# A change to a kernel

A Trainium2 kernel in Tile for eight cores. Each change is traced through the code before it is run; then its result is given, and at the end why.

## The reference

~~~python
import jax, jax.numpy as jnp
from jax import lax
import numpy as np
D_MODEL = 1024
BATCH = 1
SEQ = 256
DEPTH = 2
D_CONF = 512
CONF_KERNEL = 31
D_SHORT = 512
SHORT_KERNEL = 3
D_FF_DENSE = 2816
N_EXPERTS = 8
TOP_K = 2
D_FF_EXPERT = 3584
RMS_EPS = 1e-6
LN_EPS = 1e-5
IN_COLS = 2 * D_CONF + 3 * D_SHORT + 2 * D_MODEL
kernel_name = "hybrid_conformer_shortconv_moe_trunk"
def rmsnorm(x, g):
    xf = x.astype(jnp.float32)
    y = xf * lax.rsqrt(jnp.mean(xf * xf, axis=-1, keepdims=True) + RMS_EPS)
    return (y * g.astype(jnp.float32)).astype(x.dtype)
def layernorm(x, g, b):
    xf = x.astype(jnp.float32)
    mu = jnp.mean(xf, axis=-1, keepdims=True)
    var = jnp.mean(jnp.square(xf - mu), axis=-1, keepdims=True)
    y = (xf - mu) * lax.rsqrt(var + LN_EPS)
    return (y * g.astype(jnp.float32) + b.astype(jnp.float32)).astype(x.dtype)
def causal_dwconv(x, w):
    k, c = w.shape
    return lax.conv_general_dilated(
        x, w[:, None, :].astype(x.dtype), window_strides=(1,), padding=[(k - 1, 0)],
        dimension_numbers=("NWC", "WIO", "NWC"), feature_group_count=c)
def token_mixer(h, w_in, conv_a, conv_a_bias, ln_a_g, ln_a_b, w_a, conv_b, w_b, w_o):
    z = h @ w_in
    splits = np.cumsum([D_CONF, D_CONF, D_SHORT, D_SHORT, D_SHORT, D_MODEL]).tolist()
    a_val, a_gate, s_b, s_c, s_x, g_a, g_b = jnp.split(z, splits, axis=-1)
    a = a_val * jax.nn.sigmoid(a_gate)
    a = causal_dwconv(a, conv_a) + conv_a_bias
    a = jax.nn.silu(layernorm(a, ln_a_g, ln_a_b))
    y_a = a @ w_a
    u = causal_dwconv(s_c * s_x, conv_b)
    y_b = (s_b * u) @ w_b
    merged = jax.nn.sigmoid(g_a) * y_a + jax.nn.sigmoid(g_b) * y_b
    return merged @ w_o
def swiglu(h, w1, w3, w2):
    return (jax.nn.silu(h @ w1) * (h @ w3)) @ w2
def moe_ffn(h, router, we1, we3, we2):
    logits = (h @ router).astype(jnp.float32)
    top_vals, top_idx = lax.top_k(logits, TOP_K)
    top_w = jax.nn.softmax(top_vals, axis=-1)
    combine = jnp.sum(jax.nn.one_hot(top_idx, N_EXPERTS, dtype=jnp.float32) * top_w[..., None], axis=-2)
    combine = combine.astype(h.dtype)
    out = jnp.zeros_like(h)
    for e in range(N_EXPERTS):
        out = out + combine[..., e:e + 1] * swiglu(h, we1[e], we3[e], we2[e])
    return out
def setup_float32(seed: int = 0) -> dict:
    key = jax.random.key(0)
    keys = iter(jax.random.split(key, 64))
    nrm = lambda shape, scale: jax.random.normal(next(keys), shape, jnp.float32) * scale
    gain = lambda n: 1.0 + nrm((n,), 0.02)
    inp = {"x": nrm((BATCH, SEQ, D_MODEL), 1.0)}
    for l in range(DEPTH):
        p = f"l{l}_"
        inp[p + "norm1"] = gain(D_MODEL)
        inp[p + "w_in"] = nrm((D_MODEL, IN_COLS), D_MODEL ** -0.5)
        inp[p + "conv_a"] = nrm((CONF_KERNEL, D_CONF), CONF_KERNEL ** -0.5)
        inp[p + "conv_a_bias"] = nrm((D_CONF,), 0.02)
        inp[p + "ln_a_g"] = gain(D_CONF)
        inp[p + "ln_a_b"] = nrm((D_CONF,), 0.02)
        inp[p + "w_a"] = nrm((D_CONF, D_MODEL), D_CONF ** -0.5)
        inp[p + "conv_b"] = nrm((SHORT_KERNEL, D_SHORT), SHORT_KERNEL ** -0.5)
        inp[p + "w_b"] = nrm((D_SHORT, D_MODEL), D_SHORT ** -0.5)
        inp[p + "w_o"] = nrm((D_MODEL, D_MODEL), D_MODEL ** -0.5)
        inp[p + "norm2"] = gain(D_MODEL)
        if l % 2 == 0:
            inp[p + "ffn_w1"] = nrm((D_MODEL, D_FF_DENSE), D_MODEL ** -0.5)
            inp[p + "ffn_w3"] = nrm((D_MODEL, D_FF_DENSE), D_MODEL ** -0.5)
            inp[p + "ffn_w2"] = nrm((D_FF_DENSE, D_MODEL), D_FF_DENSE ** -0.5)
        else:
            inp[p + "router"] = nrm((D_MODEL, N_EXPERTS), D_MODEL ** -0.5)
            inp[p + "moe_w1"] = nrm((N_EXPERTS, D_MODEL, D_FF_EXPERT), D_MODEL ** -0.5)
            inp[p + "moe_w3"] = nrm((N_EXPERTS, D_MODEL, D_FF_EXPERT), D_MODEL ** -0.5)
            inp[p + "moe_w2"] = nrm((N_EXPERTS, D_FF_EXPERT, D_MODEL), D_FF_EXPERT ** -0.5)
    inp["final_norm"] = gain(D_MODEL)
    return inp
def reference_float32(x,
              l0_norm1, l0_w_in, l0_conv_a, l0_conv_a_bias, l0_ln_a_g, l0_ln_a_b, l0_w_a, l0_conv_b, l0_w_b, l0_w_o,
              l0_norm2, l0_ffn_w1, l0_ffn_w3, l0_ffn_w2,
              l1_norm1, l1_w_in, l1_conv_a, l1_conv_a_bias, l1_ln_a_g, l1_ln_a_b, l1_w_a, l1_conv_b, l1_w_b, l1_w_o,
              l1_norm2, l1_router, l1_moe_w1, l1_moe_w3, l1_moe_w2,
              final_norm):
    mixer_params = [
        (l0_w_in, l0_conv_a, l0_conv_a_bias, l0_ln_a_g, l0_ln_a_b, l0_w_a, l0_conv_b, l0_w_b, l0_w_o),
        (l1_w_in, l1_conv_a, l1_conv_a_bias, l1_ln_a_g, l1_ln_a_b, l1_w_a, l1_conv_b, l1_w_b, l1_w_o),
    ]
    norm1 = [l0_norm1, l1_norm1]
    norm2 = [l0_norm2, l1_norm2]
    dense_params = [(l0_ffn_w1, l0_ffn_w3, l0_ffn_w2)]
    moe_params = [(l1_router, l1_moe_w1, l1_moe_w3, l1_moe_w2)]
    for layer in range(DEPTH):
        x = x + token_mixer(rmsnorm(x, norm1[layer]), *mixer_params[layer])
        h = rmsnorm(x, norm2[layer])
        if layer % 2 == 0:
            x = x + swiglu(h, *dense_params[layer // 2])
        else:
            x = x + moe_ffn(h, *moe_params[layer // 2])
    return rmsnorm(x, final_norm)
_drawn_inputs = setup_float32
def setup_float32(seed=0):
    import zlib
    import numpy as np
    out = dict(_drawn_inputs(seed))
    spreads = {}
    factors = {'l0_ln_a_g': 4.146,
     'l0_ln_a_b': 10.0,
     'l1_conv_a_bias': 4.214,
     'l1_ln_a_g': 13.762,
     'l1_ln_a_b': 64.0,
     'final_norm': 21.239,
     'l0_norm2': 4.213,
     'l1_norm2': 4.19,
     'l1_norm1': 2.965}
    for name, (base, spread) in spreads.items():
        noise = np.random.default_rng([zlib.crc32(name.encode()), seed]).standard_normal(out[name].shape)
        drawn = base * np.exp(spread * noise) if base else spread * noise
        out[name] = __import__('jax').numpy.asarray(drawn.astype(out[name].dtype))
    for name, factor in factors.items():
        out[name] = (out[name] * factor).astype(out[name].dtype)
    return out
def setup_inputs():
    return {k: jnp.asarray(v).astype(jnp.bfloat16) for k, v in setup_float32(0).items()}
def reference(**inputs):
    out = reference_float32(**{k: v.astype(jnp.float32) for k, v in inputs.items()})
    return jax.tree.map(lambda v: v.astype(jnp.bfloat16), out)
~~~

## The kernel

This version passes the check below. Lines that stand in the diff are not repeated here, as marked.

~~~python
import concourse.bass as bass
import concourse.tile as tile
from concourse import mybir
from concourse.masks import make_identity
BF = mybir.dt.bfloat16
F32 = mybir.dt.float32
AL = mybir.AluOpType
AF = mybir.ActivationFunctionType
AX = mybir.AxisListType
G8 = [list(range(8))]
EIGHT = ("core_a", "core_b", "hbm")
def input_shard_spec():
    s = {}
    for l in (0, 1):
        p = f"l{l}_"
        s[p + "conv_a"] = (None, EIGHT)
        s[p + "conv_a_bias"] = (EIGHT,)
        s[p + "conv_b"] = (None, EIGHT)
        s[p + "w_a"] = (None, EIGHT)
        s[p + "w_b"] = (None, EIGHT)
        s[p + "w_o"] = (None, EIGHT)
        s[p + "norm2"] = (EIGHT,)
    s["l1_norm1"] = (EIGHT,)
    s["l0_ffn_w1"] = (None, EIGHT)
    s["l0_ffn_w3"] = (None, EIGHT)
    s["l0_ffn_w2"] = (EIGHT, None)
    s["l1_router"] = (EIGHT, None)
    s["l1_moe_w1"] = (None, None, EIGHT)
    s["l1_moe_w3"] = (None, None, EIGHT)
    s["l1_moe_w2"] = (None, EIGHT, None)
    s["final_norm"] = (EIGHT,)
    return s
def kernel(tc, ins, outs):
    nc = tc.nc
    ins = {k: v[tuple(slice(None) for _ in v.shape)] for k, v in ins.items()}
    out = outs[0]
    pid = nc.sync.partition_id()
    V, S, P, T = nc.vector, nc.scalar, nc.gpsimd, nc.tensor
    import contextlib
# ... lines 40 to 62 stand in the diff
        def one_row(r, ap, eng):
            eng.dma_start(out=rows[r:r + 1, :], in_=ap.unsqueeze(0))
        def conv_rows(l, eng):
            ca = ins[f"l{l}_conv_a"]
            cb = ins[f"l{l}_conv_b"]
            b = 11 + 16 * l
            eng.dma_start(out=rows[b:b + 15, :], in_=ca[0:30, :].rearrange("(j t) c -> j (t c)", t=2))
            eng.dma_start(out=rows[b + 15:b + 16, 0:64], in_=ca[30:31, :])
            b = 43 + 2 * l
            eng.dma_start(out=rows[b:b + 1, :], in_=cb[0:2, :].flatten().unsqueeze(0))
# ... lines 73 to 101 stand in the diff
            one_row(r, ins[n], S)
# ... lines 103 to 110 stand in the diff
            S.dma_start(out=cbias[l][:], in_=ins[f"l{l}_conv_a_bias"].unsqueeze(0))
        fnb = sb("fnb", [128, 128])
        S.dma_start(out=fnb[:], in_=ins["final_norm"].partition_broadcast(128))
        rt_b = sb("rt_b", [128, 8])
        S.dma_start(out=rt_b[:], in_=ins["l1_router"])
        for l in (0,):
            load_plain(f"wa{l}", f"l{l}_w_a", 4, 128, f"wa{l}")
            load_plain(f"wb{l}", f"l{l}_w_b", 4, 128, f"wb{l}")
# ... lines 119 to 132 stand in the diff
        V.tensor_copy(out=idb[:], in_=idf[:])
        id2 = sb("id2", [128, 64])
        V.tensor_copy(out=id2[0:64, :], in_=idf[0:64, 0:64])
        V.tensor_copy(out=id2[64:128, :], in_=idf[64:128, 64:128])
        onesf = sb("onesf", [128, 128], F32)
        V.memset(onesf[:], 1.0)
        onesb = sb("onesb", [1, 128])
        V.memset(onesb[:], 1.0)
# ... lines 141 to 146 stand in the diff
        def do_cols():
            pc = psm([128, 47], BF)
            T.transpose(pc[:], rows[:], idb[0:47, 0:47])
# ... lines 150 to 157 stand in the diff
            b = 43 + 2 * l
            V.scalar_tensor_tensor(out=wdB[l][:], in0=id2[:].unsqueeze(1).to_broadcast([128, 2, 64]), scalar=1.0,
# ... lines 160 to 183 stand in the diff
            d = wk("diag", [128, 128], F32)
            V.tensor_scalar(out=d[:], in0=idf[:], scalar1=r_ap, scalar2=None, op0=AL.mult)
            p = psm([128, 128])
            T.matmul(p[:], lhsT=onesf[:], rhs=d[:], start=True, stop=True)
            b = wk("bc", [128, 128], F32)
            S.activation(out=b[:], in_=p[:], func=AF.Copy)
            return b
        xres = sb("xres", [128, 256], F32)
# ... lines 192 to 216 stand in the diff
            w1_, w2_ = W[f"win1_{l}"], W[f"win2_{l}"]
            x, bc = xT[h], bcd[h]
            zp = pz.tile([128, 4, 128], F32, name=f"z{l}{h}", tag="z")
            tk = psm([128, 3, 64])
            for k in range(8):
                T.matmul(zp[:, 0], lhsT=w1_[:, k, 0:2, :].rearrange("p a b -> p (a b)"), rhs=x[:, k], start=k == 0, stop=k == 7)
            for k in range(8):
                T.matmul(zp[:, 1], lhsT=w1_[:, k, 3:5, :].rearrange("p a b -> p (a b)"), rhs=x[:, k], start=k == 0, stop=k == 7)
            for k in range(8):
                T.matmul(tk[:, 0], lhsT=x[:, k], rhs=w1_[:, k, 2, :], start=k == 0, stop=k == 7)
            o = 128 * h
            av = wk("av", [128, 128], F32)
            V.tensor_tensor(out=av[:], in0=zp[:, 0], in1=bc[:], op=AL.mult)
            th = wk("th", [64, 128], F32)
            S.activation(out=th[:], in_=av[64:128, :], func=AF.Tanh, scale=0.5)
            cs = wk("cs", [64, 128], F32)
            V.tensor_tensor(out=cs[:], in0=zp[0:64, 1], in1=bc[0:64, :], op=AL.mult)
            xs = wk("xs", [64, 128], F32)
            V.tensor_tensor(out=xs[:], in0=zp[64:128, 1], in1=bc[64:128, :], op=AL.mult)
            V.scalar_tensor_tensor(out=Ab[0:64, 30 + o:158 + o], in0=th[:], scalar=1.0, in1=av[0:64, :], op0=AL.add, op1=AL.mult)
            V.tensor_copy(out=Ab[64:128, 29 + o:157 + o], in_=Ab[0:64, 30 + o:158 + o])
            V.tensor_tensor(out=Pb[0:64, 2 + o:130 + o], in0=cs[:], in1=xs[:], op=AL.mult)
            V.tensor_copy(out=Pb[64:128, 1 + o:129 + o], in_=Pb[0:64, 2 + o:130 + o])
            T.matmul(tk[:, 1], lhsT=onesb[:], rhs=cbias[l][:], start=True, stop=False)
            for j in range(16):
                T.matmul(tk[:, 1], lhsT=Ab[:, o + 2 * j:o + 2 * j + 128], rhs=wdA[l][:, j, :], start=False, stop=j == 15)
            for j in range(2):
                T.matmul(tk[:, 2], lhsT=Pb[:, o + 2 * j:o + 2 * j + 128], rhs=wdB[l][:, j, :], start=j == 0, stop=j == 1)
            pay = wk("pay1", [128, 128])
            S.activation(out=pay[:, 0:64], in_=tk[:, 1], func=AF.Copy)
            sbz = wk("sbz", [128, 64], F32)
            V.tensor_scalar(out=sbz[:], in0=tk[:, 0], scalar1=rstd[h][:], scalar2=None, op0=AL.mult)
            V.tensor_tensor(out=pay[:, 64:128], in0=sbz[:], in1=tk[:, 2], op=AL.mult)
            e1 = gather("e1", pay, 128, h)
            for j in range(2):
                for k in range(8):
                    T.matmul(zp[:, 2 + j], lhsT=w2_[:, k, j, :], rhs=x[:, k], start=k == 0, stop=k == 7)
            zg = wk("zg", [128, 2, 128], F32)
            V.tensor_tensor(out=zg[:], in0=zp[:, 2:4], in1=bc[:].unsqueeze(1).to_broadcast([128, 2, 128]), op=AL.mult)
            tg = wk("tg", [128, 2, 128])
            S.activation(out=tg[:], in_=zg[:], func=AF.Tanh, scale=0.5)
            return e1, tg
        def st_ln(l, h, e1, tg):
            sc = wk("sc", [128, 512])
            V.tensor_copy(out=sc[:].rearrange("p (r c) -> p r c", c=64), in_=e1[:, :, 64:128])
            ptr = psm([128, 4, 128], BF)
            for j in range(4):
                T.transpose(ptr[:, j], sc[:, 128 * j:128 * j + 128], idb[:])
            sT = wk("sT", [128, 4, 128])
            V.tensor_copy(out=sT[:], in_=ptr[:])
            ar = wk("ar", [128, 512])
            S.activation(out=ar[:].rearrange("p (r c) -> p r c", c=64), in_=e1[:, :, 0:64], func=AF.Copy)
            st = wk("st", [128, 6], F32)
            V.bn_stats(out=st[:], in_=ar[:])
            mv = wk("mv", [128, 2], F32)
            V.bn_aggr(out=mv[:], in_=st[:])
            r = rstd_of(mv[:, 1:2], 1.0, 1e-5)
            an = wk("an", [128, 512])
            V.tensor_scalar(out=an[:], in0=ar[:], scalar1=mv[:, 0:1], scalar2=r[:], op0=AL.subtract, op1=AL.mult)
            V.tensor_tensor(out=an[:], in0=an[:], in1=lng[l][:], op=AL.mult)
            V.tensor_tensor(out=an[:], in0=an[:], in1=lnb[l][:], op=AL.add)
            pt2 = psm([128, 4, 128], BF)
            for j in range(4):
                T.transpose(pt2[:, j], an[:, 128 * j:128 * j + 128], idb[:])
            aT = wk("aT", [128, 4, 128])
            S.activation(out=aT[:], in_=pt2[:], func=AF.Silu)
            py = psm([128, 2, 128])
            for j in range(4):
                T.matmul(py[:, 1], lhsT=W[f"wb{l}"][:, j, :], rhs=sT[:, j], start=j == 0, stop=j == 3)
            for j in range(4):
                T.matmul(py[:, 0], lhsT=W[f"wa{l}"][:, j, :], rhs=aT[:, j], start=j == 0, stop=j == 3)
            m = wk("m12", [128, 2, 128], F32)
            V.scalar_tensor_tensor(out=m[:], in0=tg[:], scalar=1.0, in1=py[:], op0=AL.add, op1=AL.mult)
            pay = wk("pay2", [128, 128])
            V.tensor_tensor(out=pay[:], in0=m[:, 0], in1=m[:, 1], op=AL.add)
            return gather("e2", pay, 128, h)
        def hilo(pay, v, n):
            V.tensor_copy(out=pay[:, 128:128 + n], in_=v)
            V.tensor_tensor(out=pay[:, 128 + n:128 + 2 * n], in0=v, in1=pay[:, 128:128 + n], op=AL.subtract)
        def tail(h, scale, psum, gcol, logits=False):
            o = 128 * h
            xr = xres[:, o:o + 128]
            V.scalar_tensor_tensor(out=xr, in0=psum, scalar=scale, in1=xr, op0=AL.mult, op1=AL.add)
            F = 146 if logits else 130
            pay = wk(f"pay3_{F}", [128, F])
            sq = wk("sq", [128, 128], F32)
            S.activation(out=sq[:], in_=xr, func=AF.Square)
            pss = psm([128, 16])
            T.matmul(pss[:, 0:1], lhsT=sq[:], rhs=onesf[:, 0:1], start=True, stop=True)
            if logits:
# ... lines 307 to 313 stand in the diff
                hilo(pay, pss[:, 0:1], 1)
            return gather(f"e3_{F}", pay, F, h)
        def st_wo(l, h, e2, gcol, logits=False):
            p = psm([128, 128])
            for k in range(8):
                T.matmul(p[:], lhsT=W[f"wo{l}"][:, k, :], rhs=e2[:, k], start=k == 0, stop=k == 7)
            return tail(h, 0.5, p[:], gcol, logits)
        def after_e3(h, e3):
            xT[h] = e3[:, :, 0:128]
            ss = wk("ss3", [128, 1], F32)
            V.tensor_reduce(out=ss[:], in_=e3[:, :, 128:130], axis=AX.XY, op=AL.add)
            rstd[h] = rstd_of(ss[:], 1024, 1e-6)
            bcd[h] = bcast(rstd[h][:])
        def st_ffn(h, e3):
            x = e3[:, :, 0:128]
            u1 = psm([128, 3, 128])
            u3 = psm([128, 3, 128])
            for w, u in ((W["w1"], u1), (W["w3"], u3)):
                for f in range(3):
                    for k in range(8):
                        T.matmul(u[:, f], lhsT=w[:, k, f * 128:f * 128 + 128], rhs=x[:, k], start=k == 0, stop=k == 7)
            after_e3(h, e3)
            bcb = bcd[h][:].unsqueeze(1).to_broadcast([128, 3, 128])
            s1 = wk("s1", [128, 3, 128])
            s3 = wk("s3", [128, 3, 128])
            V.tensor_tensor(out=s1[:], in0=u1[:], in1=bcb, op=AL.mult)
            sg = wk("sg", [128, 3, 128])
            S.activation(out=sg[:], in_=s1[:], func=AF.Silu)
# ... lines 342 to 348 stand in the diff
                    for f in range(3):
                        T.matmul(p[:, d], lhsT=w2[:, f, (4 * q + d) * 128:(4 * q + d + 1) * 128], rhs=g[:, f], start=f == 0, stop=f == 2)
                if q == 0:
                    V.tensor_copy(out=pay[:, 0:4], in_=p[:])
                else:
                    S.activation(out=pay[:, 4:8], in_=p[:], func=AF.Copy)
            return a2a("ef", pay, 128, h)
        def st_fsum(h, ef, gcol):
            p = psm([128, 128])
            for r in range(8):
                T.matmul(p[:], lhsT=idb[:], rhs=ef[:, r], start=r == 0, stop=r == 7)
            return tail(h, 1.0, p[:], gcol)
        HH = (0, 1)
        z = [st_z(0, h) for h in HH]
        do_wd(1)
        V.tensor_copy(out=rt_f[:], in_=rt_b[:])
        e2 = [st_ln(0, h, *z[h]) for h in HH]
        e3 = [st_wo(0, h, e2[h], cols[:, 8:9]) for h in HH]
        ef = [st_ffn(h, e3[h]) for h in HH]
        e5 = [st_fsum(h, ef[h], cols[:, 9:10]) for h in HH]
        for h in HH:
            after_e3(h, e5[h])
# ... lines 371 to 381 stand in the diff
            V.tensor_reduce(out=st[:], in_=e[:, :, 128:146].rearrange("p r (t c) -> p c r t", t=2), axis=AX.XY, op=AL.add)
            rs = rstd_of(st[:, 0:1], 1024, 1e-6)
            lg = wk("lg", [128, 8], F32)
            V.tensor_scalar(out=lg[:], in0=st[:, 1:9], scalar1=rs[:], scalar2=None, op0=AL.mult)
            m8 = wk("m8", [128, 8], F32)
            V.max(out=m8[:], in_=lg[:])
            ix = wk("ix", [128, 8], mybir.dt.uint32)
# ... lines 389 to 394 stand in the diff
            S.activation(out=t_[:], in_=d[:], func=AF.Tanh, scale=0.5)
# ... lines 396 to 467 stand in the diff
~~~

## The check

Each version is built for the chip and then run in the instruction-level simulator with its race detector on. The run must end, and the outputs must be finite and agree with the reference within bounds. A version can fail by a data race, a semaphore race, a deadlock, NaN or inf, wrong values, a read of memory that it has not written, or a refusal by the build. The simulator fills memory that was never written with NaN and refuses most reads of bytes that still belong to an earlier tile. Tile gives a tile its slot at its first write; tiles of one tag take their slots in the order in which the code first writes them, while other ready work may be reordered; a deadlock over slots is found when the kernel is built.

## Change 1, to the kernel above

~~~diff
--- before.py
+++ after.py
@@ -40,23 +40,32 @@
     es = contextlib.ExitStack()
     with es:
         pool = es.enter_context(tc.sbuf_pool(name="sb", bufs=1))
-        work = es.enter_context(tc.sbuf_pool(name="wk", bufs=2))
-        wes = es.enter_context(tc.sbuf_pool(name="we", bufs=2))
+        wes = es.enter_context(tc.sbuf_pool(name="we", bufs=4))
+        small = es.enter_context(tc.sbuf_pool(name="sm", bufs=2))
+        phA = contextlib.ExitStack()
+        es.enter_context(phA)
+        poolA = phA.enter_context(tc.sbuf_pool(name="sa", bufs=1))
+        work = phA.enter_context(tc.sbuf_pool(name="wk", bufs=2))
         ps1 = contextlib.ExitStack()
         es.enter_context(ps1)
         pz = ps1.enter_context(tc.psum_pool(name="pz", bufs=2))
         pm = ps1.enter_context(tc.psum_pool(name="pm", bufs=6))
         def sb(name, shape, dt=BF):
             return pool.tile(shape, dt, name=name)
-        def wk(name, shape, dt=BF):
-            return work.tile(shape, dt, name=name, tag=name)
+        def sa(name, shape, dt=BF):
+            return poolA.tile(shape, dt, name=name)
+        cur = [work]
+        def wk(name, shape, dt=BF, tag=None):
+            return cur[0].tile(shape, dt, name=name, tag=tag or name)
+        def sk(name, shape, dt=BF):
+            return small.tile(shape, dt, name=name, tag=name)
         cnt = [0]
         def psm(shape, dt=F32):
             cnt[0] += 1
             return pm.tile(shape, dt, name=f"pm{cnt[0]}", tag="pm")
-        x_tok = sb("x_tok", [128, 2, 1024])
+        x_tok = sa("x_tok", [128, 2, 1024])
         xv = ins["x"][0].rearrange("(h p) d -> p h d", p=128)
-        rows = sb("rows", [47, 128])
+        rows = sa("rows", [47, 128])
         V.memset(rows[:], 0.0)
         nc.sync.dma_start(out=x_tok[:, 0, :], in_=xv[:, 0, :])
         S.dma_start(out=rows[0:8, :], in_=ins["l0_norm1"].rearrange("(k p) -> k p", p=128))
@@ -73,29 +82,38 @@
             eng.dma_start(out=rows[b + 1:b + 2, 0:64], in_=cb[2:3, :])
         conv_rows(0, S)
         nc.sync.dma_start(out=x_tok[:, 1, :], in_=xv[:, 1, :])
-        x_own = sb("x_own", [128, 2, 128])
+        x_own = sa("x_own", [128, 2, 128])
         nc.sync.dma_start(out=x_own[:], in_=xv[:, :, bass.ds(pid * 128, 128)])
         W = {}
+        hist = []
+        def ld(dst, src, probe):
+            if len(hist) >= 4:
+                nc.sync.value_load(hist[-4].bitcast(mybir.dt.int32))
+            nc.sync.dma_start(out=dst, in_=src)
+            hist.append(probe)
         def load_win(l):
             w = ins[f"l{l}_w_in"]
-            t1 = sb(f"win1_{l}", [128, 8, 5, 64])
-            t2 = sb(f"win2_{l}", [128, 8, 2, 128])
+            t1 = sa(f"win1_{l}", [128, 8, 5, 64])
+            t2 = sa(f"win2_{l}", [128, 8, 2, 128])
             v1 = w[:, 0:2560].rearrange("(k p) (j q) -> p k j q", p=128, q=512)
             v2 = w[:, 2560:4608].rearrange("(k p) (j q) -> p k j q", p=128, q=1024)
             for k in range(8):
-                nc.sync.dma_start(out=t1[:, k], in_=v1[:, k, :, bass.ds(pid * 64, 64)])
+                if l == 0:
+                    nc.sync.dma_start(out=t1[:, k], in_=v1[:, k, :, bass.ds(pid * 64, 64)])
+                else:
+                    ld(t1[:, k], v1[:, k, :, bass.ds(pid * 64, 64)], t1[0:1, k, 0, 0:2])
             for k in range(0, 8, 2):
                 for j in range(2):
-                    nc.sync.dma_start(out=t2[:, k:k + 2, j], in_=v2[:, k:k + 2, j, bass.ds(pid * 128, 128)])
+                    ld(t2[:, k:k + 2, j], v2[:, k:k + 2, j, bass.ds(pid * 128, 128)], t2[0:1, k, j, 0:2])
             W[f"win1_{l}"], W[f"win2_{l}"] = t1, t2
         def load_plain(key, name, K, M, tag, pad=None):
-            t = sb(tag, [128, K, pad or M])
+            t = sa(tag, [128, K, pad or M])
             if pad:
                 V.memset(t[:, :, M:pad], 0.0)
             src = ins[name].rearrange("(k p) f -> p k f", p=128)
             step = max(1, 800 // M)
             for k in range(0, K, step):
-                nc.sync.dma_start(out=t[:, k:min(K, k + step), 0:M], in_=src[:, k:min(K, k + step)])
+                ld(t[:, k:min(K, k + step), 0:M], src[:, k:min(K, k + step)], t[0:1, k, 0:2])
             W[key] = t
         load_win(0)
         for r, n in ((8, "l0_norm2"), (9, "l1_norm1"), (10, "l1_norm2")):
@@ -103,8 +121,8 @@
         conv_rows(1, S)
         lng, lnb, cbias = {}, {}, {}
         for l in (0, 1):
-            lng[l] = sb(f"lng{l}", [128, 512])
-            lnb[l] = sb(f"lnb{l}", [128, 512])
+            lng[l] = sa(f"lng{l}", [128, 512])
+            lnb[l] = sa(f"lnb{l}", [128, 512])
             cbias[l] = sb(f"cbias{l}", [1, 64])
             S.dma_start(out=lng[l][:], in_=ins[f"l{l}_ln_a_g"].partition_broadcast(128))
             S.dma_start(out=lnb[l][:], in_=ins[f"l{l}_ln_a_b"].partition_broadcast(128))
@@ -119,14 +137,32 @@
             load_plain(f"wo{l}", f"l{l}_w_o", 8, 128, f"wo{l}")
         load_plain("w1", "l0_ffn_w1", 8, 352, "w1", 384)
         load_plain("w3", "l0_ffn_w3", 8, 352, "w3", 384)
-        w2 = sb("w2", [128, 3, 1024])
+        w2 = sa("w2", [128, 3, 1024])
         V.memset(w2[96:128, 2, :], 0.0)
-        nc.sync.dma_start(out=w2[:, 0:2, :], in_=ins["l0_ffn_w2"][0:256, :].rearrange("(k p) f -> p k f", p=128))
-        nc.sync.dma_start(out=w2[0:96, 2, :], in_=ins["l0_ffn_w2"][256:352, :])
+        for k in range(3):
+            n = 128 if k < 2 else 96
+            ld(w2[0:n, k, :], ins["l0_ffn_w2"][128 * k:128 * k + n, :], w2[0:1, k, 0:2])
         load_win(1)
         load_plain("wa1", "l1_w_a", 4, 128, "wa1")
         load_plain("wb1", "l1_w_b", 4, 128, "wb1")
         load_plain("wo1", "l1_w_o", 8, 128, "wo1")
+        EW = []
+        w2ring = [sb(f"w2r{i}", [128, 4, 1024]) for i in range(4)]
+        for t in w2ring:
+            P.memset(t[64:128, 3, :], 0.0)
+        for e in range(8):
+            w13 = wes.tile([128, 8, 896], BF, name=f"w13_{e}", tag="w13")
+            w2e = w2ring[e % 4]
+            s1_ = ins["l1_moe_w1"][e].rearrange("(k p) f -> p k f", p=128)
+            s3_ = ins["l1_moe_w3"][e].rearrange("(k p) f -> p k f", p=128)
+            for k in range(0, 8, 2):
+                ld(w13[:, k:k + 2, 0:448], s1_[:, k:k + 2], w13[0:1, k, 0:2])
+            for k in range(0, 8, 2):
+                ld(w13[:, k:k + 2, 448:896], s3_[:, k:k + 2], w13[0:1, k, 448:450])
+            for f in range(4):
+                n = 128 if f < 3 else 64
+                ld(w2e[0:n, f], ins["l1_moe_w2"][e][128 * f:128 * f + n, :], w2e[0:1, f, 0:2])
+            EW.append((w13, w2e))
         idf = sb("idf", [128, 128], F32)
         make_identity(nc, idf[:])
         idb = sb("idb", [128, 128])
@@ -141,6 +177,18 @@
         nhalf = sb("nhalf", [128, 1], F32)
         V.memset(nhalf[:], -0.5)
         rt_f = sb("rt_f", [128, 8], F32)
+        onesq = sb("onesq", [128, 128])
+        V.memset(onesq[:], 1.0)
+        io8 = sb("io8", [128, 8], F32)
+        P.iota(io8[:], pattern=[[1, 8]], base=0, channel_multiplier=0, allow_small_or_imprecise_dtypes=True)
+        iosf = sb("iosf", [128, 256], F32)
+        P.iota(iosf[:], pattern=[[1, 256]], base=0, channel_multiplier=0, allow_small_or_imprecise_dtypes=True)
+        iop = sb("iop", [128, 1], F32)
+        P.iota(iop[:], pattern=[[0, 1]], base=0, channel_multiplier=1, allow_small_or_imprecise_dtypes=True)
+        ios = sb("ios", [128, 256])
+        V.tensor_copy(out=ios[:], in_=iosf[:])
+        tri = sb("tri", [128, 128])
+        V.tensor_scalar(out=tri[:], in0=iosf[:, 0:128], scalar1=iop[:], scalar2=None, op0=AL.is_gt)
         cols = sb("cols", [128, 47], F32)
         colsb = sb("colsb", [128, 47])
         wdA, wdB = {}, {}
@@ -150,8 +198,8 @@
             V.tensor_copy(out=cols[:], in_=pc[:])
             V.tensor_copy(out=colsb[:], in_=cols[:])
         def do_wd(l):
-            wdA[l] = sb(f"wdA{l}", [128, 16, 64])
-            wdB[l] = sb(f"wdB{l}", [128, 2, 64])
+            wdA[l] = sa(f"wdA{l}", [128, 16, 64])
+            wdB[l] = sa(f"wdB{l}", [128, 2, 64])
             b = 11 + 16 * l
             V.scalar_tensor_tensor(out=wdA[l][:], in0=id2[:].unsqueeze(1).to_broadcast([128, 16, 64]), scalar=0.5,
                                    in1=colsb[:, b:b + 16].unsqueeze(2).to_broadcast([128, 16, 64]), op0=AL.mult, op1=AL.mult)
@@ -160,24 +208,24 @@
                                    in1=colsb[:, b:b + 2].unsqueeze(2).to_broadcast([128, 2, 64]), op0=AL.mult, op1=AL.mult)
         do_cols()
         do_wd(0)
-        def gather(name, pay, F, h):
-            r = wk(name, [128, 8, F])
+        def gather(name, pay, F, h, tag=None):
+            r = sk(name, [128, 8, F]) if F == 146 else wk(name, [128, 8, F], tag=tag)
             with tc.collective(replica_groups=G8, shared_outs=[r[:]], sems=1, stream=h) as cc:
                 (recv,) = cc.sems
                 inc = cc.remote_dma_broadcast_einops(r[:], pay[:], remote_sem=recv, repeat="R p f -> S p R f")
                 cc.wait_inc(recv, inc, acquire=[r[:]])
             return r
         def a2a(name, pay, F, h):
-            r = wk(name, [128, 8, F])
+            r = wk(name, [128, 8, F], tag="e1")
             with tc.collective(replica_groups=G8, shared_outs=[r[:]], sems=1, stream=h) as cc:
                 (recv,) = cc.sems
                 inc = cc.remote_dma_broadcast_einops(r[:], pay[:], remote_sem=recv, rearrange="R p S f -> S p R f")
                 cc.wait_inc(recv, inc, acquire=[r[:]])
             return r
         def rstd_of(ss_ap, n, eps):
-            m = wk("ms", [128, 1], F32)
+            m = sk("ms", [128, 1], F32)
             V.tensor_scalar(out=m[:], in0=ss_ap, scalar1=1.0 / n, scalar2=eps, op0=AL.mult, op1=AL.add)
-            r = wk("rs", [128, 1], F32)
+            r = sk("rs", [128, 1], F32)
             P.tensor_tensor(out=r[:], in0=m[:], in1=nhalf[:], op=AL.pow)
             return r
         def bcast(r_ap):
@@ -192,25 +240,25 @@
         xT = {}
         rstd, bcd = {}, {}
         for h in (0, 1):
-            t = wk("xT0", [128, 8, 128])
+            t = wk("xT0", [128, 8, 130], tag="e3_130")[:, :, 0:128]
             for q in range(2):
                 p = psm([128, 4, 128], BF)
                 for k in range(4):
                     T.transpose(p[:, k], x_tok[:, h, (4 * q + k) * 128:(4 * q + k + 1) * 128], idb[:])
                 V.tensor_tensor(out=t[:, 4 * q:4 * q + 4], in0=p[:],
                                 in1=cols[:, 4 * q:4 * q + 4].unsqueeze(2).to_broadcast([128, 4, 128]), op=AL.mult)
-            junk = wk("junk", [128, 1024])
+            junk = wk("junk", [128, 1024], tag="e1")
             ss = wk("ss", [128, 1], F32)
             S.activation(out=junk[:], in_=x_tok[:, h, :], func=AF.Square, accum_out=ss[:])
             rstd[h] = rstd_of(ss[:], 1024, 1e-6)
-            xT[h] = t[:]
+            xT[h] = t
             bcd[h] = bcast(rstd[h][:])
         for h in (0, 1):
             p = psm([128, 128], BF)
             T.transpose(p[:], x_own[:, h, :], idb[:])
             V.tensor_copy(out=xres[:, h * 128:(h + 1) * 128], in_=p[:])
-        Ab = sb("Ab", [128, 288])
-        Pb = sb("Pb", [128, 260])
+        Ab = sa("Ab", [128, 288])
+        Pb = sa("Pb", [128, 260])
         V.memset(Ab[:], 0.0)
         V.memset(Pb[:], 0.0)
         def st_z(l, h):
@@ -307,7 +355,9 @@
                 xg = wk("xg", [128, 128], F32)
                 V.tensor_scalar(out=xg[:], in0=xr, scalar1=gcol, scalar2=None, op0=AL.mult)
                 T.matmul(pss[:, 1:9], lhsT=xg[:], rhs=rt_f[:], start=True, stop=True)
-                S.activation(out=pay[:, 0:128], in_=xg[:], func=AF.Copy)
+                pxt = psm([128, 128])
+                T.transpose(pxt[:], xg[:], idf[:])
+                S.activation(out=pay[:, 0:128], in_=pxt[:], func=AF.Copy)
                 hilo(pay, pss[:, 0:9], 9)
             else:
                 V.tensor_scalar(out=pay[:, 0:128], in0=xr, scalar1=gcol, scalar2=None, op0=AL.mult)
@@ -342,7 +392,7 @@
             V.tensor_tensor(out=s3[:], in0=u3[:], in1=bcb, op=AL.mult)
             g = wk("g", [128, 3, 128])
             V.tensor_tensor(out=g[:], in0=sg[:], in1=s3[:], op=AL.mult)
-            pay = wk("payf", [128, 8, 128])
+            pay = wk("payf", [128, 8, 128], tag="e2")
             for q in range(2):
                 p = psm([128, 4, 128])
                 for d in range(4):
@@ -371,11 +421,21 @@
         z = [st_z(1, h) for h in HH]
         e2 = [st_ln(1, h, *z[h]) for h in HH]
         e3 = [st_wo(1, h, e2[h], cols[:, 10:11], True) for h in HH]
-        hT = sb("hT", [128, 8, 256])
-        combbc = sb("combbc", [128, 8, 256])
+        phA.close()
+        poolB = es.enter_context(tc.sbuf_pool(name="pB", bufs=1))
+        cur[0] = es.enter_context(tc.sbuf_pool(name="wkB", bufs=2))
+        sb = lambda name, shape, dt=BF: poolB.tile(shape, dt, name=name)
+        gring = [sb(f"gr{i}", [128, 4, 256]) for i in range(2)]
+        yring = [sb(f"yr{i}", [128, 2, 1024]) for i in range(2)]
+        for t in gring:
+            P.memset(t[64:128, 3, :], 0.0)
+        for t in yring:
+            P.memset(t[:, 1, :], 0.0)
+        xn = sb("xn", [128, 2, 1024])
         xtok = sb("xtokf", [128, 2, 128], F32)
-        io8 = sb("io8", [128, 8], F32)
-        P.iota(io8[:], pattern=[[1, 8]], base=0, channel_multiplier=0, allow_small_or_imprecise_dtypes=True)
+        M = sb("M", [128, 2, 8])
+        comb = sb("comb", [128, 2, 8])
+        rkb = sb("rkb", [128, 2, 8])
         for h in HH:
             e = e3[h]
             st = wk("rsum", [128, 9], F32)
@@ -389,6 +449,12 @@
             V.max_index(out=ix[:], in_max=m8[:], in_values=lg[:])
             ixf = wk("ixf", [128, 2], F32)
             V.tensor_copy(out=ixf[:], in_=ix[:, 0:2])
+            c1 = wk("c1", [128, 8])
+            c2 = wk("c2", [128, 8])
+            V.tensor_scalar(out=c1[:], in0=io8[:], scalar1=ixf[:, 0:1], scalar2=None, op0=AL.is_equal)
+            V.tensor_scalar(out=c2[:], in0=io8[:], scalar1=ixf[:, 1:2], scalar2=None, op0=AL.is_equal)
+            V.tensor_tensor(out=M[:, h], in0=c1[:], in1=c2[:], op=AL.add)
+            V.tensor_scalar(out=xn[:, h].rearrange("p (r c) -> p r c", c=128), in0=e[:, :, 0:128], scalar1=rs[:], scalar2=None, op0=AL.mult)
             d = wk("dlt", [128, 1], F32)
             V.tensor_tensor(out=d[:], in0=m8[:, 0:1], in1=m8[:, 1:2], op=AL.subtract)
             t_ = wk("tnh", [128, 1], F32)
@@ -396,72 +462,148 @@
             wv = wk("wv", [128, 2], F32)
             V.tensor_scalar(out=wv[:, 0:1], in0=t_[:], scalar1=0.5, scalar2=0.5, op0=AL.mult, op1=AL.add)
             V.tensor_scalar(out=wv[:, 1:2], in0=t_[:], scalar1=-0.5, scalar2=0.5, op0=AL.mult, op1=AL.add)
-            c1 = wk("c1", [128, 8], F32)
-            c2 = wk("c2", [128, 8], F32)
-            V.tensor_scalar(out=c1[:], in0=io8[:], scalar1=ixf[:, 0:1], scalar2=wv[:, 0:1], op0=AL.is_equal, op1=AL.mult)
-            V.tensor_scalar(out=c2[:], in0=io8[:], scalar1=ixf[:, 1:2], scalar2=wv[:, 1:2], op0=AL.is_equal, op1=AL.mult)
-            comb = wk("comb", [128, 8], F32)
-            V.tensor_tensor(out=comb[:], in0=c1[:], in1=c2[:], op=AL.add)
-            bc = bcast(rs[:])
-            V.tensor_tensor(out=hT[:, :, h * 128:h * 128 + 128], in0=e[:, :, 0:128],
-                            in1=bc[:].unsqueeze(1).to_broadcast([128, 8, 128]), op=AL.mult)
-            for x_ in range(8):
-                b = bcast(comb[:, x_:x_ + 1])
-                V.tensor_copy(out=combbc[:, x_, h * 128:h * 128 + 128], in_=b[:])
+            V.tensor_scalar(out=c1[:], in0=c1[:], scalar1=wv[:, 0:1], scalar2=None, op0=AL.mult)
+            V.scalar_tensor_tensor(out=comb[:, h], in0=c2[:], scalar=wv[:, 1:2], in1=c1[:], op0=AL.mult, op1=AL.add)
             p = psm([128, 128])
             T.transpose(p[:], xres[:, h * 128:h * 128 + 128], idf[:])
             V.tensor_copy(out=xtok[:, h], in_=p[:])
+        pr = psm([128, 3, 8])
+        T.matmul(pr[:, 0], lhsT=tri[:], rhs=M[:, 0], start=True, stop=True)
+        T.matmul(pr[:, 1], lhsT=onesq[:], rhs=M[:, 0], start=True, stop=False)
+        T.matmul(pr[:, 1], lhsT=tri[:], rhs=M[:, 1], start=False, stop=True)
+        T.matmul(pr[:, 2], lhsT=onesq[:], rhs=M[:, 0], start=True, stop=False)
+        T.matmul(pr[:, 2], lhsT=onesq[:], rhs=M[:, 1], start=False, stop=True)
+        cnt_i = sb("cnt_i", [1, 16], mybir.dt.int32)
+        V.tensor_scalar(out=cnt_i[0:1, 0:8], in0=pr[0:1, 2], scalar1=1.0, scalar2=None, op0=AL.max)
+        cf = sb("cf", [1, 8], F32)
+        V.tensor_scalar(out=cf[:], in0=pr[0:1, 2], scalar1=128.5, scalar2=511.0, op0=AL.is_gt, op1=AL.mult)
+        V.tensor_scalar(out=cnt_i[0:1, 8:16], in0=cf[:], scalar1=1.0, scalar2=None, op0=AL.add)
+        for h in HH:
+            rk1 = wk("rk1", [128, 8], F32)
+            V.scalar_tensor_tensor(out=rk1[:], in0=pr[:, h], scalar=1.0, in1=M[:, h], op0=AL.add, op1=AL.mult)
+            V.tensor_scalar(out=rkb[:, h], in0=rk1[:], scalar1=-1.0, scalar2=None, op0=AL.add)
+        Pg = sb("Pg", [128, 2, 8, 256])
+        Cw = sb("Cw", [128, 2, 8, 256])
+        for q in range(4):
+            for h in HH:
+                V.tensor_tensor(out=Pg[:, h, 2 * q:2 * q + 2], in0=ios[:].unsqueeze(1).to_broadcast([128, 2, 256]),
+                                in1=rkb[:, h, 2 * q:2 * q + 2].unsqueeze(2).to_broadcast([128, 2, 256]), op=AL.is_equal)
+        for q in range(4):
+            for h in HH:
+                V.tensor_tensor(out=Cw[:, h, 2 * q:2 * q + 2], in0=Pg[:, h, 2 * q:2 * q + 2],
+                                in1=comb[:, h, 2 * q:2 * q + 2].unsqueeze(2).to_broadcast([128, 2, 256]), op=AL.mult)
         ps1.close()
-        with tc.psum_pool(name="pu", bufs=2) as pu, tc.psum_pool(name="po", bufs=1) as po:
+        ne, n2 = [], []
+        I = mybir.EngineType
+        for e in range(16):
+            r = T.value_load(cnt_i[0:1, e:e + 1], min_val=1, max_val=512 if e >= 8 else 256)
+            sr = T.shape_register(e)
+            T.move_shape([sr], [[(1, r)]])
+            (ne if e < 8 else n2).append(sr)
+        with tc.psum_pool(name="po", bufs=1) as po:
             po_t = {(h, n): po.tile([128, 512], F32, name=f"po{h}{n}") for h in HH for n in range(2)}
+            wkb = [po.tile([128, 512], F32, name=f"wb{i}") for i in range(4)]
+            for i in range(4):
+                V.memset(wkb[i][:], 0.0)
+            bi = [0]
+            def bank():
+                bi[0] += 1
+                return wkb[bi[0] % 4]
+            def evac(i, out_, in_):
+                if i % 2 == 0:
+                    S.activation(out=out_, in_=in_, func=AF.Copy)
+                else:
+                    V.tensor_copy(out=out_, in_=in_)
             for e in range(8):
-                w1e = wes.tile([128, 8, 448], BF, name=f"w1e{e}", tag="w1e")
-                w3e = wes.tile([128, 8, 448], BF, name=f"w3e{e}", tag="w3e")
-                w2e = wes.tile([112, 4, 1024], BF, name=f"w2e{e}", tag="w2e")
-                for k in range(0, 8, 2):
-                    nc.sync.dma_start(out=w1e[:, k:k + 2], in_=ins["l1_moe_w1"][e].rearrange("(k p) f -> p k f", p=128)[:, k:k + 2])
-                    nc.sync.dma_start(out=w3e[:, k:k + 2], in_=ins["l1_moe_w3"][e].rearrange("(k p) f -> p k f", p=128)[:, k:k + 2])
-                for f in range(4):
-                    nc.sync.dma_start(out=w2e[:, f], in_=ins["l1_moe_w2"][e][112 * f:112 * f + 112, :])
-                for f in range(4):
-                    u = pu.tile([128, 2, 256], F32, name=f"u{e}{f}", tag="u")
-                    for q, w in ((0, w1e), (1, w3e)):
-                        for k in range(8):
-                            T.matmul(u[0:112, q], lhsT=w[:, k, 112 * f:112 * f + 112], rhs=hT[:, k], start=k == 0, stop=k == 7)
-                    sg = wk("msg", [112, 256])
-                    S.activation(out=sg[:], in_=u[0:112, 0], func=AF.Silu)
-                    s3 = wk("ms3", [112, 256])
-                    V.tensor_tensor(out=s3[:], in0=u[0:112, 1], in1=combbc[0:112, e, :], op=AL.mult)
-                    g = wk("mg", [112, 256])
-                    V.tensor_tensor(out=g[:], in0=sg[:], in1=s3[:], op=AL.mult)
-                    for h in HH:
-                        for n in range(2):
-                            T.matmul(po_t[h, n][:], lhsT=g[:, 128 * h:128 * h + 128], rhs=w2e[:, f, 512 * n:512 * n + 512],
-                                     start=(e == 0 and f == 0), stop=(e == 7 and f == 3))
+                w13, w2e = EW[e]
+                xg = wk("xge", [128, 8, 256])
+                for q in range(4):
+                    b = bank()
+                    for k in range(2):
+                        for h in HH:
+                            T.matmul(b[:, 256 * k:256 * k + 256].shape_from_register(ne[e]),
+                                     lhsT=xn[:, h, (2 * q + k) * 128:(2 * q + k + 1) * 128],
+                                     rhs=Pg[:, h, e, :].shape_from_register(ne[e]), start=h == 0, stop=h == 1)
+                    evac(q, xg[:, 2 * q:2 * q + 2], b[:].rearrange("p (a b) -> p a b", b=256))
+                b = bank()
+                ct = wk("ct", [128, 4, 128])
+                pv = b[:, 0:256].bitcast(BF).rearrange("p (a b) -> p a b", b=128)
+                for h in HH:
+                    for blk in range(2):
+                        T.transpose(pv[:, 2 * blk + h], Cw[:, h, e, 128 * blk:128 * blk + 128], idb[:])
+                V.tensor_copy(out=ct[:], in_=pv)
+                sg = wk("msg", [128, 4, 256])
+                g = gring[e % 2]
+                def stage1(b, i, c0):
+                    for k in range(8):
+                        T.matmul(b[:, 256 * i:256 * i + 256].shape_from_register(ne[e]), lhsT=w13[:, k, c0:c0 + 128],
+                                 rhs=xg[:, k, :].shape_from_register(ne[e]), start=k == 0, stop=k == 7)
+                def mul(i, b, slot):
+                    a, f = 64 * (i % 2), i // 2
+                    V.tensor_tensor(out=g[a:a + 64, f, :], in0=sg[a:a + 64, f, :],
+                                    in1=b[64 - a:128 - a, 256 * slot:256 * slot + 256], op=AL.mult)
+                b1 = bank()
+                stage1(b1, 0, 0)
+                stage1(b1, 1, 128)
+                S.activation(out=sg[:, 0:2, :], in_=b1[:].rearrange("p (a b) -> p a b", b=256), func=AF.Silu)
+                b2 = bank()
+                stage1(b2, 0, 256)
+                stage1(b2, 1, 384)
+                S.activation(out=sg[:, 2, :], in_=b2[:, 0:256], func=AF.Silu)
+                S.activation(out=sg[0:64, 3, :], in_=b2[0:64, 256:512], func=AF.Silu)
+                mul(0, b2, 1)
+                b3 = bank()
+                stage1(b3, 0, 512)
+                stage1(b3, 1, 640)
+                for i in range(1, 5):
+                    mul(i, b3, (i - 1) // 2)
+                b4 = bank()
+                stage1(b4, 0, 768)
+                for i in range(5, 7):
+                    mul(i, b4, 0)
+                y = yring[e % 2]
+                for n in range(2):
+                    b = bank()
+                    for f in range(4):
+                        kk = 128
+                        T.matmul(b[:], lhsT=g[0:kk, f, 0:128], rhs=w2e[0:kk, f, 512 * n:512 * n + 512], start=f == 0, stop=f == 3)
+                    evac(n, y[:, 0, 512 * n:512 * n + 512], b[:])
+                for n in range(2):
+                    b = bank()
+                    for f in range(4):
+                        kk = 128
+                        T.matmul(b[:].shape_from_register(n2[e]), lhsT=g[0:kk, f, 128:256],
+                                 rhs=w2e[0:kk, f, 512 * n:512 * n + 512].shape_from_register(n2[e]), start=f == 0, stop=f == 3)
+                    evac(n, y[:, 1, 512 * n:512 * n + 512], b[:])
+                for h in HH:
+                    for n in range(2):
+                        T.matmul(po_t[h, n][:], lhsT=ct[:, h, :], rhs=y[:, 0, 512 * n:512 * n + 512], start=e == 0, stop=False)
+                        T.matmul(po_t[h, n][:].shape_from_register(n2[e]), lhsT=ct[:, 2 + h, :],
+                                 rhs=y[:, 1, 512 * n:512 * n + 512].shape_from_register(n2[e]), start=False, stop=e == 7)
             pf = []
             for h in HH:
-                pay = wk("paym", [128, 8, 128])
+                pay = wk("payf", [128, 8, 128], tag="e2")
                 V.tensor_copy(out=pay[:, 0:4], in_=po_t[h, 0][:].rearrange("p (a b) -> p a b", b=128))
                 S.activation(out=pay[:, 4:8], in_=po_t[h, 1][:].rearrange("p (a b) -> p a b", b=128), func=AF.Copy)
-                pf.append(a2a("em", pay, 128, h))
+                pf.append(a2a("ef", pay, 128, h))
             fin = []
             for h in HH:
-                p = pu.tile([128, 128], F32, name=f"ms{h}", tag="u")
+                p = bank()[:, 0:128]
                 for r in range(8):
-                    T.matmul(p[:], lhsT=idb[:], rhs=pf[h][:, r], start=r == 0, stop=r == 7)
+                    T.matmul(p, lhsT=idb[:], rhs=pf[h][:, r], start=r == 0, stop=r == 7)
                 xf = wk("xf", [128, 128], F32)
-                V.tensor_tensor(out=xf[:], in0=p[:], in1=xtok[:, h], op=AL.add)
+                V.tensor_tensor(out=xf[:], in0=p, in1=xtok[:, h], op=AL.add)
                 pay = wk("payo", [128, 130])
                 jk = wk("jk", [128, 128], F32)
                 ss = wk("sso", [128, 1], F32)
                 S.activation(out=jk[:], in_=xf[:], func=AF.Square, accum_out=ss[:])
                 V.tensor_tensor(out=pay[:, 0:128], in0=xf[:], in1=fnb[:], op=AL.mult)
                 hilo(pay, ss[:], 1)
-                fin.append(gather("eo", pay, 130, h))
+                fin.append(gather("e3_130", pay, 130, h))
             for h in HH:
                 ss = wk("ss3", [128, 1], F32)
                 V.tensor_reduce(out=ss[:], in_=fin[h][:, :, 128:130], axis=AX.XY, op=AL.add)
                 r = rstd_of(ss[:], 1024, 1e-6)
-                o = wk("oo", [128, 8, 128])
+                o = wk("oo", [128, 8, 128], tag="e2")
                 V.tensor_scalar(out=o[:], in0=fin[h][:, :, 0:128], scalar1=r[:], scalar2=None, op0=AL.mult)
                 nc.sync.dma_start(out=out[0, h * 128:h * 128 + 128, :].rearrange("p (a b) -> p a b", b=128), in_=o[:])
~~~

### Trace

**Step 1. Hunks in order.**
- Pools: `wes` goes from 2 to 4 buffers. New `sm`, plus `sa` and `wk` inside `phA`, which closes before the MoE phase.
- Loads: `ld` puts `nc.sync.value_load(hist[-4]...)` before most sync DMAs. `w2` is loaded in three pieces.
- Expert weights: new `EW` loop placed before the first compute. `w13` uses a tag with 4 slots; `w2ring` is four fixed tiles in `pool`.
- Constants: `onesq`, `io8`, `iosf`, `iop`, `ios`, `tri`.
- `wdA`/`wdB`, `Ab`/`Pb` move to `sa`. `gather`, `a2a`, `xT0`, `junk`, `payf` share tags. `rstd_of` uses `sm`.
- `tail` with logits sends a transposed `xg`.
- MoE: routing masks `M`, ranks `rkb`, gather matrices `Pg`, `Cw`, counts in registers, shaped matmuls, banks `wkb` and `po_t`.
- Finish: `bank()` slices and reused collective names.

**Step 2. Space.** Per-partition bytes: `w13` is 8·896·2 = 14336, four slots 57344. `w2ring` is 4·8192 = 32768. `sa` adds to about 59720: `win1` 10240, `win2` 8192, `w1`/`w3` 12288, `w2` 6144, `x_tok` 4096, and the rest. The visible `wk` tags sum to about 22.5 KB, doubled 45 KB. `sm` takes about 4.8 KB and constants about 5.7 KB. The sum is near 205400 against about 208 KiB usable, as the Trainium skill's SBUF page states. Some tags lie in omitted lines, so this is not exact, but it leaves about 7 KB. Phase B drops 105 KB and adds `Pg` 8192, `Cw` 8192, `yr` 8192, `xn` 4096, `gr` 4096 and smaller tiles, which is less.

PSUM at the MoE phase: `ps1.close()` frees all eight banks; `po_t` takes four and `wkb` four. That is eight.

**Step 3. Probes in `ld`.** `t1[0:1, k, 0, 0:2]` is two bf16, bitcast to one int32. Each probe lies inside the destination of its own DMA: `w13[0:1, k, 448:450]` is in the `448:896` load, and `w2e[0:1, f, 0:2]` is in row 0. The load is queued first, then read three or more loads later. No unwritten byte is read.

**Step 4. `w13` rotation.** The first writes for e = 0..3 take four slots. `w13_4` waits for the release of `w13_0`, whose last reader is `stage1(b4, 0, 768)` at e = 0. Does that reader depend on anything behind `w13_4` on the sync queue? `stage1` reads `w13` and `xg`; `xg` comes from `xn` and `Pg`. These need layer 1's weights, all loaded earlier. No cycle so far.

**Step 5. `w2ring` rotation.** The lines are `w2e = w2ring[e % 4]` and `ld(w2e[0:n, f], ins["l1_moe_w2"][e][...])`, in one loop over e = 0..7, followed by `EW.append((w13, w2e))`.

Trips by hand:
- e = 0 writes `w2ring[0]` with expert 0's rows and appends that tile.
- e = 3 writes `w2ring[3]`.
- e = 4 writes `w2ring[0]` again, now with expert 4's rows. No `tile()` call is made, so this is the same tile object and no slot change takes place.
- e = 7 writes `w2ring[3]` with expert 7's rows.

The question is whether a reader of expert 0's rows is recorded between e = 0 and e = 4. The readers are `rhs=w2e[0:kk, f, 512 * n:512 * n + 512]`, in the compute loop, which is traced after the whole loading loop. The only read before e = 4 is the probe, `w2e[0:1, f, 0:2]`.

Dependencies follow the traced order of accesses. The load of e = 4 is therefore a write after write against e = 0's load, and the matmul at compute e = 0 reads after the write of e = 4. Compute e = 0 waits for, and receives, expert 4's down projection. Likewise 1 gets 5, 2 gets 6, 3 gets 7. Experts 4..7 get the right rows.

`w13` escapes this because each trip makes its own tile. `w2ring` is the one that does not.

**Step 6. Does that order become a deadlock instead?** If the sync queue keeps program order, e = 4's w2 loads come after `w13_4`'s loads, which wait for stage 1 of expert 0. Stage 2 of expert 0 waits for the w2 load of e = 4. Stage 1 comes before stage 2 and does not read `w2ring`, so the chain runs: stage 1 of 0, `w13_4`, `w2ring[0]`, stage 2 of 0. For e = 1, stage 1 waits on nothing later than stage 2 of 0, then `w13_5`, then `w2ring[1]`. At e = 3 it is `w13_7`, `w2ring[3]`. For e = 4 all is loaded. If the w2 loads overtake, it is only easier. No cycle.

**Step 7. Column mapping in stage 1.** Blocks 0..2 are w1 columns 0..383; block 3 holds w1's 384..447 in rows 0..63 and w3's 0..63 in rows 64..127. `mul(0, b2, 1)` reads `b2[64:128, 256:512]` into `g[0:64, 0]`. For i = 1 it reads `b3[0:64, 0:256]`, w3 64..127, into `g[64:128, 0]`; i = 6 reads `b4[64:128]` into `g[0:64, 3]`. These fit. One input is PSUM and one SBUF, so the two-SBUF quadrant hazard on the Trainium skill's VectorE page does not arise. The rows 64..127 of `g[:, 3]` are set by `P.memset`, and the matching `w2ring` rows likewise.

**Step 8. Ranks and routing.** `tri` is column > partition, so `pr[:,0]` counts earlier tokens; `pr[:,1]` adds all of half 0. `rkb` is (rank+1)·M−1, giving −1 when not routed, and never equal to `ios`. Groups in `pr` open one after another in disjoint columns; earlier groups have finished, so clearing bits does no harm. Counts: `max(…,1)`, and 1 or 512 for the second block. Values up to 255 are exact in bf16.

**Step 9. Shaped matmuls and stale columns.** `wkb` is memset first, so unshaped columns hold finite data. Garbage token rows of `y` meet zero rows of `ct`. Garbage can multiply from expert to expert through reused banks (`silu(stale)*stale`), but many stale partners start as zeros or as `ct` bits, so an overflow within eight experts looks unlikely, though it is not excluded. `yring` row block 1 is zeroed once. The `po_t` second matmul has `start=False` after a full-bank `start`, so it adds.

**Step 10. Other collective and tag reuse.** `e3` with F = 146 is in `sm`, which outlives `phA`. `tail` now sends tokens on partitions, and `xn` scales by `rs` per partition, which agrees. Register use by the many `value_load`s cannot be settled here; the Trainium skill does not say.

**Step 11. Weighing.** The fault in step 5 is certain on every schedule: four of eight experts are combined with another expert's `w2`. Random independent weights make the MoE term wrong by its own size for most tokens. It stays finite and ordered, so nothing earlier stops the run unless the overflow in step 9 happens or the build objects to something unseen. The forecast is that the run ends with wrong values.

Verdict before the run: it gives wrong values (chance of passing: 4 in 100).

### Result

The version gave wrong values.

~~~text
AssertionError: relative error 4.364192e-01 > 2e-2
assert 0.4364192081536803 < 0.02
~~~

## Trying a fix

Step 5 found it: `0.4364192081536803` against 0.02 is the error left when experts 0..3 use the `w2` rows of 4..7. Each refill of `w2ring` must be traced after stage 2 of the expert it replaces; `gring` and `yring` are already written and read within one trip.

~~~diff
--- before.py
+++ after.py
@@ -151,5 +151,5 @@
         for t in w2ring:
             P.memset(t[64:128, 3, :], 0.0)
-        for e in range(8):
+        def load_expert(e):
             w13 = wes.tile([128, 8, 896], BF, name=f"w13_{e}", tag="w13")
             w2e = w2ring[e % 4]
@@ -164,4 +164,6 @@
                 ld(w2e[0:n, f], ins["l1_moe_w2"][e][128 * f:128 * f + n, :], w2e[0:1, f, 0:2])
             EW.append((w13, w2e))
+        for e in range(4):
+            load_expert(e)
         idf = sb("idf", [128, 128], F32)
         make_identity(nc, idf[:])
@@ -576,4 +578,6 @@
                                  rhs=w2e[0:kk, f, 512 * n:512 * n + 512].shape_from_register(n2[e]), start=f == 0, stop=f == 3)
                     evac(n, y[:, 1, 512 * n:512 * n + 512], b[:])
+                if e < 4:
+                    load_expert(e + 4)
                 for h in HH:
                     for n in range(2):
~~~

Experts 0..3 are still loaded ahead. Expert e + 4 is loaded after the last traced read of expert e's `w13` and `w2e`, so Tile orders each refill behind those reads, and `EW` keeps its order. Space, load count and zero padding stay unchanged. A refill waits only on earlier experts, so it adds no cycle. The remaining risk is a second numerical fault in routing or stale columns that the wrong weights hid. Chance of passing: 85 in 100.

The patched version passed the check.

The run confirms that every expert now meets its own `w2` rows within the bound; it does not test `w13` apart, and the patched version was not run on a chip. The patch cures the fault, giving up only the refill of `w2ring` ahead of its readers. "waits only on earlier experts" omits `ld`'s probes, which also wait for the same expert's earlier loads.

## Why change 1 failed

The rule comes from Tile's dependence model, which follows the order in which the code makes accesses: a read gets the last write traced before it, so a refill traced ahead of the read replaces its data without any race. Before the change each trip called `wes.tile(..., tag="w2e")` just before its reads, which protected these lines.

A chip would be harmed too, because the program itself orders the overwrite before the read (not run).

The trace in hindsight. Step 5 decided it, by tracing e = 0 and e = 4 into `w2ring[0]` with only the probe between them. Step 6 rightly turned the order into wrong data and not a deadlock; the run ended. Step 2 rested partly on tags in left-out lines, and step 10 left the registers open. The patched version keeps those pools, registers and shaped matmuls and passes, so space, registers and the stale-column overflow of step 9 do not fail this check; no chip run shows it. Step 9's overflow estimate was a guess.

To carry over. When a prefetch loop is hoisted ahead of its consumers, compare its trip count with the number of fixed ring tiles: a tile indexed by `e % 4` and rewritten before its reader is traced hands that reader the later data, whereas a fresh `tile()` per trip keeps them apart.
